# A change to a kernel

A Trainium2 kernel in raw Bass. Each change is traced through the code before it is run; then its result is given, and at the end why.

## The inputs

From the reference program:

~~~python
D_MODEL = 1024
BATCH = 1
SEQ = 1024
DEPTH = 1
NORM_EPS = 1e-6
RWKV_HEAD = 64
RWKV_HEADS = 8
RWKV_DIM = RWKV_HEADS * RWKV_HEAD
DECAY_LORA = 64
ICLR_LORA = 64
GATE_LORA = 160
GN_EPS = 64e-5
MLA_HEADS = 8
Q_LORA = 256
KV_LORA = 128
NOPE_DIM = 64
ROPE_DIM = 32
V_DIM = 64
ROPE_THETA = 10000.0
Q_BLOCK = 128
D_FF = 4 * D_MODEL
RWKV_SIZES = (RWKV_DIM, RWKV_DIM, RWKV_DIM, DECAY_LORA, ICLR_LORA, GATE_LORA)
RWKV_COLS = 3 * RWKV_DIM + DECAY_LORA + ICLR_LORA + GATE_LORA
IN_SIZES = (RWKV_COLS, Q_LORA, KV_LORA, ROPE_DIM, D_MODEL, D_MODEL)
IN_COLS = RWKV_COLS + Q_LORA + KV_LORA + ROPE_DIM + 2 * D_MODEL
kernel_name = 'hybrid_rwkv7_mla_gated_block'
_drawn_inputs = setup_inputs
def setup_inputs(seed: int = 0) -> dict:
    key = jax.random.key(seed)
    ks = jax.random.split(key, 32)
    f32 = jnp.float32
    L = DEPTH
    def nrm(k, shape, scale):
        return jax.random.normal(k, shape, f32) * scale
    def gain(k, shape):
        return 1.0 + 0.05 * jax.random.normal(k, shape, f32)
    return {
        'x': jax.random.normal(ks[0], (BATCH, SEQ, D_MODEL), f32),
        'positions': jnp.broadcast_to(jnp.arange(SEQ, dtype=jnp.int32)[None, :], (BATCH, SEQ)),
        'norm_mix': gain(ks[1], (L, D_MODEL)),
        'w_in': nrm(ks[2], (L, D_MODEL, IN_COLS), D_MODEL ** -0.5),
        'mu_shift': jax.random.uniform(ks[3], (L, RWKV_COLS), f32, 0.0, 1.0),
        'w0': jax.random.uniform(ks[4], (L, RWKV_DIM), f32, -6.0, 1.0),
        'w_up': nrm(ks[5], (L, DECAY_LORA, RWKV_DIM), 0.5 * DECAY_LORA ** -0.5),
        'a0': nrm(ks[6], (L, RWKV_DIM), 0.5),
        'a_up': nrm(ks[7], (L, ICLR_LORA, RWKV_DIM), 0.5 * ICLR_LORA ** -0.5),
        'g_up': nrm(ks[8], (L, GATE_LORA, RWKV_DIM), GATE_LORA ** -0.5),
        'k_k': 0.85 + 0.05 * jax.random.normal(ks[9], (L, RWKV_DIM), f32),
        'k_a': gain(ks[10], (L, RWKV_DIM)),
        'r_k': nrm(ks[11], (L, RWKV_HEADS, RWKV_HEAD), 0.1),
        'ln_w': gain(ks[12], (L, RWKV_DIM)),
        'ln_b': nrm(ks[13], (L, RWKV_DIM), 0.02),
        'w_o_rwkv': nrm(ks[14], (L, RWKV_DIM, D_MODEL), RWKV_DIM ** -0.5),
        'q_norm': gain(ks[15], (L, Q_LORA)),
        'w_uq': nrm(ks[16], (L, Q_LORA, MLA_HEADS * (NOPE_DIM + ROPE_DIM)), Q_LORA ** -0.5),
        'kv_norm': gain(ks[17], (L, KV_LORA)),
        'w_ukv': nrm(ks[18], (L, KV_LORA, MLA_HEADS * (NOPE_DIM + V_DIM)), KV_LORA ** -0.5),
        'w_o_mla': nrm(ks[19], (L, MLA_HEADS * V_DIM, D_MODEL), (MLA_HEADS * V_DIM) ** -0.5),
        'w_out': nrm(ks[20], (L, D_MODEL, D_MODEL), D_MODEL ** -0.5),
        'norm_ffn': gain(ks[21], (L, D_MODEL)),
        'w_ff_up': nrm(ks[22], (L, D_MODEL, D_FF), D_MODEL ** -0.5),
        'w_ff_down': nrm(ks[23], (L, D_FF, D_MODEL), D_FF ** -0.5),
        'norm_final': gain(ks[24], (D_MODEL,)),
    }
def setup_inputs(seed=0):
    import zlib
    import numpy as np
    out = dict(_drawn_inputs(seed))
    spreads = {}
    factors = {'w_up': 7.22,
     'k_k': 29.616,
     'k_a': 3.076,
     'ln_w': 17.054,
     'ln_b': 40.959,
     'q_norm': 8.0,
     'kv_norm': 8.0,
     'norm_ffn': 3.563,
     'r_k': 3.512}
    for name, (base, spread) in spreads.items():
        noise = np.random.default_rng([zlib.crc32(name.encode()), seed]).standard_normal(out[name].shape)
        drawn = base * np.exp(spread * noise) if base else spread * noise
        out[name] = jnp.asarray(drawn.astype(out[name].dtype))
    for name, factor in factors.items():
        out[name] = (out[name] * factor).astype(out[name].dtype)
    return out
~~~

## The kernel

This version passes the check below. Parts that the changes do not touch are left out, as marked.

~~~python
import numpy as np
import concourse.bass as bass
from concourse import mybir
from contextlib import ExitStack
F32, F32R, I32 = mybir.dt.float32, mybir.dt.float32r, mybir.dt.int32
ALU = mybir.AluOpType
ACT = mybir.ActivationFunctionType
AXX = mybir.AxisListType.X
P = 128
T, D, FF = 1024, 1024, 4096
NT, KD, NF = T // P, D // P, FF // P
HALF = 512
NH = 8
RH = 64
RD = NH * RH
RC = RD // P
# ... lines 17 to 23 left out
CH = 64
NC = T // CH
BL = 32
# ... lines 27 to 65 left out
BANKS = (2, 6, 7, 4, 5, 3, 0, 1)
def evacuated_act(n):
    return sum(kind in "qk" or kind == "v" and j % 2 == 0 for kind, _, j in OUTS[:n + 1])
# ... lines 69 to 74 stand in the diff
def halves(u):
    return 1 if u // NH < 4 else 2
# ... lines 77 to 84 left out
        self.sem, self.base, self.n = sem, 0, 0
# ... lines 86 to 90 left out
        self.outer, self.per = self.base + self.n, per
# ... lines 92 to 97 left out
        self.sem, self.start = sem, start
# ... lines 99 to 127 left out
NS = NG // 2
ND = len(DOWN) * NS
def down_loads(s):
    return sum(1 + sum(at is not None for at in DOWN[t // NS][1:3]) for t in range(s % 2, s + 1, 2))
# ... lines 132 to 137 left out
def program(nc, a, out):
    ctx = ExitStack()
    top = {}
    def place(at_kb, *tensors):
        with ExitStack() as here:
            if at_kb:
                here.enter_context(nc.sbuf_tensor(f"gap{len(top)}", [P, int(at_kb * KB)], F32))
            got = [here.enter_context(nc.sbuf_tensor(n, s, t)) for n, s, t in tensors]
        used = at_kb + sum(int(np.prod(s[1:])) for _, s, _ in tensors) / KB
        top[tensors[0][0]] = used
        assert used <= 207, (tensors[0][0], used)
        return got
    def sem(name):
        return ctx.enter_context(nc.semaphore(name))
    with ctx:
        (ident, vcol, vrow, bones, small, cneg, cmask, cosv, sinv, kr, rope_t,
         lam, sbon, psums, bsel) = place(
# ... lines 155 to 158 left out
            ("lam", [P, RC, NC], F32), ("sbon", [P, NT, RC, 2], F32), ("psums", [P, 2, NT * NH], F32),
# ... lines 160 to 192 left out
        zdif, zw, iclr, kk, rn, cum, einv, edec, ar, zk, bT = place(
            107.25, ("zdif", [P, T], F32), ("zw", [P, T], F32), ("iclr", [P, T], F32), ("kk", [P, T], F32),
            ("rn", [P, T], F32), ("cum", [P, T], F32), ("einv", [P, T], F32), ("edec", [P, NC, CH + 1], F32),
            ("ar", [P, RC, 2, T], F32), ("zk", [P, RC, T], F32), ("bT", [P, RC, T], F32))
        wau = cmask[:].rearrange("p a b -> p (a b)")
        lcs = rope_t[:].rearrange("p a h j -> p (a h j)")
        lst, = place(203.3125, ("lst", [P, NT * 2 * BL], F32))
# ... lines 200 to 210 stand in the diff
        assert top["mq_even"] <= 91 and top["tt"] <= 139.3125 and top["zdif"] == 203.3125
        mq = (mq_even, mq_odd)
# ... lines 213 to 255 left out
        for w, at in (("A11", 179), ("A22", 183), ("A12", 59), ("S3", 63), ("S2", 67), ("S1", 187), ("S4", 191)):
            split[w] = place(at, (f"{w}_hi", [P, 4, P], F32R), (f"{w}_lo", [P, 4, P], F32R))
        c1, = place(71, ("c1", [P, 2, HALF], F32))
# ... lines 259 to 275 left out
        z_raw = [place(at, (f"z_raw{n}", [P, 2, HALF], F32))[0] for n, at in enumerate((107, 111, 119, 123))]
# ... lines 277 to 290 left out
        ps = [ctx.enter_context(nc.psum_tensor(f"bank{i}", [P, 512], F32)) for i in range(8)]
# ... lines 292 to 324 left out
        s_rs = sem("q_rope_summed")
# ... lines 326 to 386 left out
        s_iba = sem("inverse_blocks_evacuated_act")
        s_ibd = sem("inverse_blocks_evacuated_dve")
        s_wm = sem("mv_product")
        s_we = sem("mv_evacuated")
        s_twm = sem("solved_mv_product")
# ... lines 392 to 398 stand in the diff
        s_st = sem("state_ready")
        s_ym = sem("y_product")
        s_yc = sem("y_centered")
# ... lines 402 to 409 left out
        s_yt = sem("yT_evacuated")
# ... lines 411 to 451 left out
        dch, ach, pch = Chain(sem("dve_chain")), Chain(sem("act_chain")), Chain(sem("pool_chain"))
# ... lines 453 to 458 left out
        def uq_parts(dst, src):
# ... lines 460 to 463 left out
            return [(rope[:, :, 0], by_group[:, :, :, NOPE:QH]),
# ... lines 465 to 472 stand in the diff
            return slice(CH * (m ^ h), CH * (m ^ h) + CH)
        def by_pair(x):
            return x.rearrange("p (q h v) -> p q h v", h=2, v=RH)
# ... lines 476 to 481 left out
        with nc.Block() as block:
            @block.sync
            def _(sp):
# ... lines 485 to 489 left out
                for name, rows, w in VROWS[4:]:
                    r0 = VAT[name]
                    src = a["r_k"][0].rearrange("(r q) k -> r (q k)", r=rows) if name == "r_k" else a[name][0].rearrange("(r w) -> r w", w=P)
                    sp.dma_start(vrow[r0:r0 + rows, 0:w], src).then_inc(s_vec, 16)
# ... lines 494 to 503 left out
                def store_chunk(w):
# ... lines 505 to 508 left out
                    elif n == NRC - 2:
# ... lines 510 to 512 left out
                    elif n == NRC - 1:
# ... lines 514 to 517 left out
                    elif 2 * RC <= n < 3 * RC:
# ... lines 519 to 530 left out
                sp.dma_start(kT[NOPE:QH, 1:NH, :], kT[NOPE:QH, 0:1, :].to_broadcast([ROPE, NH - 1, T])).then_inc(s_rd, 16)
                sp.wait_ge(s_eg, 16)
                for k in range(4):
                    g, j = k // 2, k % 2
                    sp.wait_ge(s_rs, k + 1)
# ... lines 536 to 601 left out
                sp.wait_ge(s_pj, 2 * NW)
                sp.wait_ge(s_ibm, 2 * RC)
# ... lines 604 to 610 stand in the diff
                def load_wo(n, b):
                    for w in range(2):
# ... lines 613 to 616 left out
                sp.wait_ge(s_iba, 2 * RC)
                sp.wait_ge(s_ibd, 2 * RC)
# ... lines 619 to 625 stand in the diff
                for h in range(2):
                    sp.wait_ge(s_m[h], 2 * NT)
# ... lines 628 to 630 left out
                sp.wait_ge(s_ym, NT - 2)
# ... lines 632 to 636 left out
                sp.wait_ge(s_ym, NT)
# ... lines 638 to 752 left out
            def _(pool):
                pch(pool, nc.gpsimd.memset(small[:, 250:251], NORM_EPS))
                pch(pool, nc.gpsimd.memset(ident[:], 0.0))
# ... lines 756 to 760 left out
                pch(pool, nc.gpsimd.memset(cneg[:], 0.0))
                nc.gpsimd.affine_select(out=cneg[:], in_=cneg[:], compare_op=ALU.is_ge, fill=NEG, base=0,
                                        pattern=[[-1, P]], channel_multiplier=1).then_inc(s_cst2, 1)
                def rotate(x1, x2, o1, o2, cos, sin, t):
# ... lines 765 to 767 left out
                    pch(pool, nc.gpsimd.tensor_tensor(t[3], x1, sin, ALU.mult))
# ... lines 769 to 772 left out
                nc.gpsimd.tensor_scalar(cosn[:], cosv[:].unsqueeze(2).to_broadcast([P, NT, NH, 16]), 1.0, 0.0, ALU.mult, ALU.add)
                for w, sign in enumerate((-1.0, 1.0)):
                    ins = nc.gpsimd.tensor_scalar(sinn[:, :, :, w, :], sinv[:].unsqueeze(2).to_broadcast([P, NT, NH // 2, 16]),
# ... lines 776 to 782 left out
                for k in range(4):
# ... lines 784 to 787 left out
                    nc.gpsimd.tensor_tensor(qr[:, j, :], rp_cos[:], rp_sin[:], ALU.add).then_inc(s_rs, 1)
# ... lines 789 to 803 left out
                pch(pool, nc.gpsimd.memset(cmask[:, 1, :], 1.0))
                for w, base in ((0, -1), (1, 0)):
                    pch(pool, nc.gpsimd.affine_select(out=cmask[:, 1, w * P:(w + 1) * P], in_=cmask[:, 1, w * P:(w + 1) * P],
                                                      compare_op=ALU.is_ge, fill=0.0, base=base, pattern=[[1, P]],
                                                      channel_multiplier=-1))
                for r in (0, CH):
                    for w, kind in enumerate((1, 0, 1)):
                        ins = nc.gpsimd.tensor_scalar(cm3[r:r + CH, w * CH:(w + 1) * CH], cmask[r:r + CH, 1, kind * P + r:kind * P + r + CH],
                                                      1.0, 0.0, ALU.mult, ALU.add)
                        if (r, w) != (CH, 2):
                            pch(pool, ins)
# ... lines 815 to 817 left out
                pch(pool, nc.gpsimd.memset(xs[:], 0.0))
                nc.gpsimd.memset(xs[:].rearrange("p b s t -> p b (s t)")[:, :, 0:BL * BL:BL + 1], 1.0).then_inc(s_x0, 1)
                pool.wait_ge(s_x0, 1)
                pool.wait_ge(s_xst, 32)
                nc.gpsimd.memset(tt[:], 0.0).then_inc(s_z0z, 1)
# ... lines 823 to 829 stand in the diff
                pool.wait_ge(s_ls, 48 * RC)
# ... lines 831 to 847 stand in the diff
                        for h in range(2):
                            v0 = slice(h * RH, (h + 1) * RH)
                            ins = nc.gpsimd.tensor_scalar(bonus(i)[:, c * P + h * RH:c * P + (h + 1) * RH], nat[:, i % 3, c, 3, v0],
# ... lines 851 to 853 left out
                    nc.gpsimd.tensor_tensor(bonus(i), bonus(i), lnb[:], ALU.add).then_inc(s_bv, 1)
                    pool.wait_ge(s_bv, i + 1)
                def finish_y(i):
                    y = yc[:, i % 3, :]
                    pool.wait_ge(s_yn, i + 1)
                    pch(pool, nc.gpsimd.tensor_tensor(y, y, lnw[:], ALU.mult))
                    nc.gpsimd.tensor_tensor(y, y, bonus(i), ALU.add).then_inc(s_pn, 1)
                    pool.wait_ge(s_pn, i + 1)
# ... lines 862 to 868 stand in the diff
                            pool.wait_ge(s_m[h], 2 * NT)
                        make_bonus(NT - 2)
                    if i >= 2:
# ... lines 872 to 879 stand in the diff
                    nc.gpsimd.tensor_tensor(b11r[:, :, sl], t2r[:, :, sl], b11r[:, :, sl], ALU.subtract).then_inc(s_tp.sem, 1)
# ... lines 881 to 889 left out
            def _(act):
# ... lines 891 to 910 left out
                for name, rows, w in VROWS[:4]:
                    r0 = VAT[name]
                    if name == "mu_tail":
                        for q in range(TAIL_STORES):
                            act.dma_start(vrow[r0:r0 + rows, q * w:(q + 1) * w],
                                          a["mu_shift"][0:1, RWKV_COLS - w:RWKV_COLS]).then_inc(s_vec, 16)
                        continue
                    src = a["mu_shift"][0, 0:rows * P] if name == "mu" else a[name][0]
                    act.dma_start(vrow[r0:r0 + rows, 0:w], src.rearrange("(r w) -> r w", w=P)).then_inc(s_vec, 16)
# ... lines 920 to 1002 left out
                def evac_fill(n, g, bank, func):
                    act.wait_ge(s_cp, NT + 3 + 2 * n + g)
                    act.wait_ge(s_wcl, KD + 2 + n)
                    nc.scalar.activation(fz[:, g * HALF:(g + 1) * HALF], ps[bank][:], func).then_inc(s_ce, 1)
# ... lines 1007 to 1110 left out
                def inverse_first(c):
                    act.wait_ge(s_ibm, c + 1)
                    nc.scalar.activation(xg[0:BL, 16 * c:16 * c + 16, :], ps[4 + c][0:BL, :].rearrange("p (n t) -> p n t", t=BL),
                                         ACT.Copy).then_inc(s_iba, 1)
                def inverse_second(c):
                    act.wait_ge(s_ibm, RC + c + 1)
                    nc.scalar.activation(tt[0:BL, 16 * c:16 * c + 16, BL:CH], ps[4 + c][0:BL, :].rearrange("p (n t) -> p n t", t=BL),
                                         ACT.Copy).then_inc(s_iba, 1)
# ... lines 1119 to 1146 left out
                def nat_evac(i, c):
                    act.wait_ge(s_tn, RC * i + c + 1)
                    if i >= 3:
                        act.wait_ge(s_ym, i - 2)
                        act.wait_ge(s_nv, i - 2)
                    nc.scalar.activation(nat[:, i % 3, c], ps[0][:].rearrange("p (w v) -> p w v", v=P), ACT.Copy).then_inc(s_nat, 1)
                def w_evac(i, hs):
                    n = 2 * i + hs
                    act.wait_ge(s_wm, n + 1)
                    to = by_pair(wv[:, n % 2, :])
                    src = [ps[3 + h][:, 0:P].rearrange("p (q v) -> p q v", v=RH) for h in range(2)]
                    nc.scalar.activation(to[:, :, 0], src[0], ACT.Copy)
                    for m in range(2):
                        ins = nc.scalar.activation(to[turned(0, m), :, 1], src[1][turned(1, m)], ACT.Copy)
                    ins.then_inc(s_we, 1)
                def tw_evac(i, hs):
                    n = 2 * i + hs
                    act.wait_ge(s_twm, n + 1)
                    if i >= 2:
                        act.wait_ge(s_us, 2 * (i - 1))
                    for h in range(2):
                        ins = nc.scalar.activation(by_pair(taw[:, i % 2, hs * 256:(hs + 1) * 256])[:, :, h],
                                                   ps[3 + h][:, P:2 * P].rearrange("p (q v) -> p q v", v=RH), ACT.Copy)
                    ins.then_inc(s_tw, 1)
                def tat_evac(i, hs):
                    act.wait_ge(s_tam, 2 * i + hs + 1)
                    if i >= 2:
                        act.wait_ge(s_us, 2 * (i - 1))
                    for m in range(2):
                        nc.scalar.activation(tat[:, i % 2, m, 2 * hs:2 * hs + 2], ps[1 + m][:, 384:512].rearrange("p (c t) -> p c t", t=CH),
                                             ACT.Copy).then_inc(s_tat, 1)
                def square_y(i):
                    act.wait_ge(s_yc, i + 1)
                    if i:
                        act.wait_ge(s_ysr, i)
                    nc.scalar.activation(ysq[:], yc[:, i % 3, :], ACT.Square).then_inc(s_ysq, 1)
# ... lines 1183 to 1185 left out
                def evac_y(i):
                    act.wait_ge(s_ytm, i + 1)
                    nc.scalar.activation(vT[:, i, :, :], ps[yT_bank(i)][:].rearrange("p (c t) -> p c t", t=P), ACT.Copy).then_inc(s_yt, 1)
# ... lines 1189 to 1195 stand in the diff
                        act.wait_ge(s_gup, 64)
                        nc.scalar.activation(gupt_hi[TW:2 * TW, :], gupt_in[TW:2 * TW, :], ACT.Copy).then_inc(s_zh, 1)
                    elif n == 1:
                        nc.scalar.activation(gup0_hi[:], gup0[:, 0:RD - P], ACT.Copy)
                        nc.scalar.activation(gup0_last[:], gup0[:, RD - P:RD], ACT.Copy).then_inc(s_zh, 1)
# ... lines 1201 to 1210 stand in the diff
                        o_high(0)
                        o_high(1)
# ... lines 1213 to 1217 left out
                    if j < NT:
                        nat_evac(j, 2)
# ... lines 1220 to 1225 left out
                        root_y(i - 2)
                    if j < NT:
# ... lines 1228 to 1233 stand in the diff
                def g_evac(n):
                    act.wait_ge(s_gm, n + 1)
# ... lines 1236 to 1370 left out
                def copy_c1(g):
# ... lines 1372 to 1374 left out
                    nc.scalar.activation(c1[:, g % 2, :], ps[g % 2][:], ACT.Copy).then_inc(s_c1, 1)
# ... lines 1376 to 1489 left out
            def _(dve):
# ... lines 1491 to 1609 left out
                for n, (kind, g, j) in enumerate(OUTS):
                    sl, bank = slice(g * HALF, (g + 1) * HALF), ps[BANKS[n % 8]]
# ... lines 1612 to 1614 left out
                    if kind == "x":
                        if 2 * g + j:
                            dve.wait_ge(s_rs, 2 * g + j)
                        nc.vector.tensor_tensor(rp_cos[:], bank[:], cosT[:, sl], ALU.mult).then_inc(s_qd, 1)
                    elif kind == "rot":
                        nc.vector.tensor_tensor(rp_sin[:], bank[:], sinT[:, sl], ALU.mult).then_inc(s_qd, 1)
                    elif kind == "v":
                        nc.vector.tensor_copy(vm[:, j, :], bank[:]).then_inc(s_qd, 1)
                    else:
                        nc.vector.tensor_copy((qT if kind == "q" else kT)[0:NOPE, 2 * j + 1, sl], bank[NOPE:P, :]).then_inc(s_qd, 1)
# ... lines 1625 to 1685 left out
                def shift(w):
                    n, slot = WINDOWS[w][1], w % 2
                    to = (ar[:, n, 1, :] if n < RC else zk[:, n - RC, :] if n < 2 * RC else zw[:] if n == 3 * RC else zdif[:])
# ... lines 1689 to 1727 left out
                def scale_ab(c):
# ... lines 1729 to 1736 left out
                    nc.vector.scalar_tensor_tensor(kk[:], ar[:, c, 1, :], col("r_k", c), zk[:, c, :], ALU.mult, ALU.mult).then_inc(s_rk, 1)
# ... lines 1738 to 1762 left out
                def inverse_first(c):
                    dve.wait_ge(s_ibm, c + 1)
                    nc.vector.tensor_copy(xg[CH:CH + BL, 16 * c:16 * c + 16, :],
                                          ps[4 + c][CH:CH + BL, :].rearrange("p (n t) -> p n t", t=BL)).then_inc(s_ibd, 1)
                def inverse_second(c):
                    dve.wait_ge(s_ibm, RC + c + 1)
                    nc.vector.tensor_copy(tt[CH:CH + BL, 16 * c:16 * c + 16, BL:CH],
                                          ps[4 + c][CH:CH + BL, :].rearrange("p (n t) -> p n t", t=BL)).then_inc(s_ibd, 1)
                def invert(r0, r1):
# ... lines 1772 to 1774 left out
                    for r in range(r0, r1):
                        cols, rows = r + 1, BL - 1 - r
                        shape = [P, 2, cols, rows]
                        prod = xprod[:, :, 0:cols * rows].rearrange("p b (s t) -> p b s t", t=rows)
                        later = xs[:, :, 0:cols, r + 1:BL]
                        dch(dve, nc.vector.tensor_tensor(prod, lp[:, :, r + 1:BL, r].unsqueeze(2).to_broadcast(shape),
                                                         xs[:, :, 0:cols, r:r + 1].to_broadcast(shape), ALU.mult))
# ... lines 1782 to 1834 left out
                def mask(i, hs):
                    for h in range(2):
                        dve.wait_ge(s_pr[h], 2 * i + hs + 1)
                        if i >= 3:
                            dve.wait_ge(s_ym, i - 2)
                        nc.vector.tensor_tensor(mq[h][:, i % 3, 2 * hs:2 * hs + 2].rearrange("p c w t -> p c (w t)"),
                                                ps[1 + h][:, 0:384].rearrange("p (c q) -> p c q", c=2),
                                                cm3.unsqueeze(1).to_broadcast([P, 2, 3 * CH]), ALU.mult).then_inc(s_m[h], 1)
                def u_add(n):
# ... lines 1844 to 1846 left out
                    if i >= 2:
                        dve.wait_ge(s_ym, i - 1)
                    for h in range(2):
                        ins = nc.vector.tensor_tensor(by_pair(usb[:, i % 2, :])[r:r + CH, :, h], ps[5 + h][r:r + CH, 0:256].rearrange("p (c v) -> p c v", v=RH),
                                                      by_pair(taw[:, i % 2, :])[turned(h, n % 2), :, h], ALU.add)
                    ins.then_inc(s_us, 1)
# ... lines 1853 to 1872 stand in the diff
                    dve.wait_ge(s_ysr, i + 1)
                    nc.vector.tensor_scalar(small[:, 40:48], small[:, 56:64], 1.0 / RH, GN_EPS, ALU.mult, ALU.add).then_inc(s_yv, 1)
                def y_scale(i):
                    dve.wait_ge(s_yr, i + 1)
                    inv_root(small[:, 64:72], small[:, 48:56], small[:, 40:48], small[:, 72:80])
                    y = yc[:, i % 3, :].rearrange("p (h v) -> p h v", v=RH)
                    nc.vector.tensor_tensor(y, y, small[:, 64:72].unsqueeze(2).to_broadcast([P, NH, RH]), ALU.mult).then_inc(s_yn, 1)
                def finish_y(i):
# ... lines 1881 to 1883 left out
                    dch(dve, nc.vector.tensor_tensor(yc[:, i % 3, :], yc[:, i % 3, :], lnw[:], ALU.mult))
                    nc.vector.tensor_tensor(yc[:, i % 3, :], yc[:, i % 3, :], bonus_last[:, i - (NT - 2), :], ALU.add).then_inc(s_pn, 1)
# ... lines 1886 to 1930 left out
                def y_gated(g, c):
                    dve.wait_ge(s_ge, RC * g + c + 1)
                    dve.wait_ge(s_yt, NT // 2 * (g + 1))
# ... lines 1934 to 2051 left out
                def sums_low(dst, raw, at):
                    for k in range(4):
                        dve.wait_ge(*s_hTh(at + k + 1))
# ... lines 2055 to 2062 left out
                def weight_sum(w, g):
                    ua, ub = up_a[g % 2], up_b[g % 2]
                    at = ("S1", "S2", "S3", "S4").index(w)
# ... lines 2066 to 2080 left out
                def block11(g):
# ... lines 2082 to 2086 left out
                    nc.vector.tensor_tensor(f11[:, g % 2, :], c1[:, g % 2, :], ps[(4, 5)[g] if g < 2 else 7][:], ALU.add).then_inc(s_add, 1)
                def v_sum(g):
# ... lines 2089 to 2094 left out
                    nc.vector.tensor_tensor(vsum[:], c1[:, g % 2, :], ps[2][:], ALU.add).then_inc(s_add, 1)
# ... lines 2096 to 2276 left out
            def _(pe):
# ... lines 2278 to 2292 left out
                def project_c(i, k0=0, k1=KD):
                    if i >= 2 and k0 == 0:
                        pe.wait_ge(s_ce, i - 1)
                    tok = slice(i * P, (i + 1) * P)
# ... lines 2297 to 2339 left out
                def project(n):
                    kind, g, j = OUTS[n]
                    bank = ps[BANKS[n % 8]]
# ... lines 2343 to 2350 left out
                    if kind == "v":
                        tok = slice(j * P, (j + 1) * P)
# ... lines 2353 to 2429 left out
                def fill(bank, g, j0, j1):
                    for j in range(j0, j1):
                        k = j // 3
                        st, mv = ((fw_hi, uT[0]), (fw_lo, uT[0]), (fw_hi, uT[1]))[j % 3]
# ... lines 2434 to 2525 left out
                def l_products(c):
# ... lines 2527 to 2529 left out
                    for i in range(NT):
                        for h, m in ((0, 0), (1, 1), (0, 1), (1, 0)):
                            rows, tok = slice(64 * h, 64 * h + 64), slice(i * P + CH * m, i * P + CH * m + CH)
# ... lines 2533 to 2536 left out
                def inverse_first():
                    pe.wait_ge(s_zz, 16 * 8)
                    pe.wait_ge(*s_bn(1))
                    for n in range(NT * NH):
                        for m in range(2):
                            rows = slice(CH * m, CH * m + CH)
# ... lines 2543 to 2546 left out
                def inverse_second():
                    for n in range(NT * NH):
                        if n % 16 == 0:
                            pe.wait_ge(s_iba, n // 16 + 1)
                            pe.wait_ge(s_ibd, n // 16 + 1)
                        for m in range(2):
                            rows = slice(CH * m, CH * m + CH)
# ... lines 2554 to 2578 left out
                def naturals(i, c):
                    tok = slice(i * P, (i + 1) * P)
                    if i or c:
                        pe.wait_ge(s_nat, RC * i + c)
                    if i == NT // 2 and c == 0:
                        pe.wait_ge(s_v, 32 * RC)
                    for w, src in enumerate((ar[:, c, 0, tok], bT[:, c, tok], zk[:, c, tok], vT[:, i, c, :])):
                        ins = nc.tensor.transpose(ps[0][:, w * P:(w + 1) * P], src, ident[:])
                    ins.then_inc(s_tn, 1)
                def products(i, hs):
                    if i and hs == 0:
                        pe.wait_ge(s_tat, 4 * i)
                    for h in range(2):
                        if i or hs:
                            pe.wait_ge(s_m[h], 2 * i + hs)
                    for q in range(2):
                        c = 2 * hs + q
                        for h, m in tiles:
                            rows, tok = slice(64 * h, 64 * h + 64), slice(i * P + CH * m, i * P + CH * m + CH)
                            nc.tensor.matmul(ps[1 + h][CH * m:CH * m + CH, q * 192:q * 192 + CH], bT[rows, c, tok], ar[rows, c, 1, tok],
                                             start=True, stop=True)
                        for h, m in tiles:
                            rows, tok = slice(64 * h, 64 * h + 64), slice(i * P + CH * m, i * P + CH * m + CH)
                            ins = nc.tensor.matmul(ps[1 + h][CH * m:CH * m + CH, q * 192 + CH:q * 192 + 3 * CH], zk[rows, c, tok],
                                                   ar[rows, c, :, tok], start=True, stop=True)
                            if q == 1 and m == 1 - h:
                                ins.then_inc(s_pr[h], 1)
                def mv(i, hs):
                    pe.wait_ge(s_nat, RC * i + 2 * hs + 2)
                    for h in range(2):
                        pe.wait_ge(s_m[h], 2 * i + hs + 1)
                    if i or hs:
                        pe.wait_ge(s_tw, 2 * i + hs)
                    for q in range(2):
                        for h in range(2):
                            for m in range(2):
                                rows = slice(CH * m, CH * m + CH)
                                ins = nc.tensor.matmul(ps[3 + h][turned(h, m), q * RH:(q + 1) * RH],
                                                       mq[h][rows, i % 3, 2 * hs + q, 1, :],
                                                       nat[rows, i % 3, 2 * hs + q, 3, h * RH:(h + 1) * RH], start=True, stop=True)
                    ins.then_inc(s_wm, 1)
                def solve_mv(i, hs):
                    pe.wait_ge(s_we, 2 * i + hs + 1)
                    for q in range(2):
                        for h in range(2):
                            for m in range(2):
                                rows, v0 = slice(CH * m, CH * m + CH), (2 * q + h) * RH
                                ins = nc.tensor.matmul(ps[3 + h][turned(h, m), P + q * RH:P + (q + 1) * RH], tt[rows, 16 * (2 * hs + q) + 2 * i + h, :],
                                                       wv[rows, (2 * i + hs) % 2, v0:v0 + RH], start=True, stop=True)
                    ins.then_inc(s_twm, 1)
                def solve_a(i, hs):
                    pe.wait_ge(s_nat, RC * i + 2 * hs + 2)
                    for h in range(2):
                        pe.wait_ge(s_m[h], 2 * i + 2)
                    if i or hs:
                        pe.wait_ge(s_tat, 2 * (2 * i + hs))
                    for c in (2 * hs, 2 * hs + 1):
                        for m, h in tiles:
                            rows, o = slice(CH * m, CH * m + CH), 384 + (c % 2) * CH
                            ins = nc.tensor.matmul(ps[1 + m][64 * h:64 * h + 64, o:o + CH],
                                                   nat[rows, i % 3, c, 0, h * RH:(h + 1) * RH], tt[rows, 16 * c + 2 * i + h, :],
                                                   start=True, stop=True)
                    ins.then_inc(s_tam, 1)
                def u_product(n):
                    i, m = n // 2, n % 2
                    pe.wait_ge(s_tat, 4 * (i + 1))
# ... lines 2645 to 2655 stand in the diff
                    pe.wait_ge(s_us, n + 1)
                    for c in range(RC):
                        for w in range(2):
                            for h in range(2):
                                o = ps[5][64 * h:64 * h + 64, 256 + c * RH:256 + (c + 1) * RH]
                                v0 = slice(h * RH, (h + 1) * RH)
                                if w == 0:
                                    nc.tensor.matmul(o, nat[r:r + CH, i % 3, c, 2, v0], nat[r:r + CH, i % 3, c, 3, v0],
                                                     start=True, stop=False)
                                else:
                                    ins = nc.tensor.matmul(o, nat[r:r + CH, i % 3, c, 1, v0],
# ... lines 2667 to 2696 stand in the diff
                        pe.wait_ge(s_yc, i + 2)
                        if i:
                            pe.wait_ge(s_yt, i)
                    else:
                        pe.wait_ge(s_yt, i - 1)
# ... lines 2702 to 2704 left out
                    for c in range(RC):
                        ins = nc.tensor.transpose(ps[yT_bank(i)][:, c * P:(c + 1) * P], yc[:, i % 3, c * P:(c + 1) * P], ident[:])
# ... lines 2707 to 2757 stand in the diff
                    c, sl = n % RC, slice((n // RC) * HALF, (n // RC + 1) * HALF)
                    hi = gup0_hi[:, c * P:(c + 1) * P] if c < RC - 1 else gup0_last[:]
                    lo = gup0_lo[:, c * P:(c + 1) * P]
                    if n == RC:
# ... lines 2762 to 2767 stand in the diff
                    nc.tensor.matmul(ps[g_bank(n)][:], gupt[0:NS3, c * P:(c + 1) * P], sgt_r[0:NS3, sl],
                                     start=False, stop=True).then_inc(s_gm, 1)
# ... lines 2770 to 2785 left out
                pe.wait_ge(s_yc, NT)
                for b in range(2):
                    pe.wait_ge(s_ul, 3 + b + 1)
                    for g in range(2):
                        if b == 0:
                            pe.wait_ge(s_ge, 5 + g)
                        elif g == 0:
# ... lines 2793 to 2796 left out
                pe.wait_ge(s_yt, NT)
# ... lines 2798 to 2803 left out
                def transpose_h(i):
# ... lines 2805 to 2808 left out
                    elif i >= 6:
# ... lines 2810 to 2855 left out
                def pair(g, par, n, first, more, rows=None):
# ... lines 2857 to 2860 left out
                    if rows is not None:
                        pe.wait_ge(*s_hTl(rows))
# ... lines 2863 to 2915 left out
                for q in range(len(DOWN) - 1):
# ... lines 2917 to 2922 left out
                    at = [down_splits(NS * q + g - 1) + 2 for g in range(NS)]
# ... lines 2924 to 2957 left out
~~~

## The check

Each version is built for the chip and then run in the instruction-level simulator with its race detector on. The run must end, and the outputs must be finite and agree with the reference within bounds. A version can fail by a data race, a semaphore race, a deadlock, NaN or inf, wrong values, a read of memory that it has not written, or a refusal by the build. The simulator fills memory that was never written with NaN and refuses most reads of bytes that still belong to an earlier tile.

## Change 1, to the kernel above

~~~diff
--- before.py
+++ after.py
@@ -69,6 +69,7 @@
 def evacuated_dve(n):
     return TABLES + sum(kind != "v" or j % 2 == 1 for kind, _, j in OUTS[:n + 1])
 FILL_UNITS = 16
+STATES = 6
 INV_FREQ = (1.0 / (np.float32(10000.0) ** (np.arange(ROPE // 2, dtype=np.float32) * np.float32(2.0 / ROPE)))).astype(np.float32)
 ROUND_MAGIC = 1.5 * 2.0 ** 23
 TWO_PI = (6.28125, 0.0019350051879882812, 3.01991598e-07)
@@ -200,11 +201,11 @@
         lp, xs, xprod, zt = place(111.25, ("lp", [P, 2, BL, BL], F32), ("xs", [P, 2, BL, BL], F32), ("xprod", [P, 2, 256], F32),
                                   ("zt", [P, BL, BL], F32))
         tt, zl, xg = place(107.25, ("tt", [P, NT * NH, CH], F32), ("zl", [P, NT * NH, BL], F32), ("xg", [P, NT * NH, BL], F32))
-        (mq_even, mq_odd, ysq, lnw, lnb, nat, yc, taw, tat, statebd, state, usb, wv, bonus_odd) = place(
+        (mq_even, mq_odd, ysq, lnw, lnb, nat, yc, taw, tat, state, usb, wv, bonus_odd) = place(
             11, ("mq_even", [P, 3, RC, 3, CH], F32), ("mq_odd", [P, 3, RC, 3, CH], F32), ("ysq", [P, RD], F32),
             ("lnw", [P, RD], F32), ("lnb", [P, RD], F32), ("nat", [P, 3, RC, 4, P], F32), ("yc", [P, 3, RD], F32),
             ("taw", [P, 2, RD], F32), ("tat", [P, 2, 2, RC, CH], F32),
-            ("statebd", [P, 4, RC, P], F32), ("state", [P, 2, RC, RH], F32),
+            ("state", [P, STATES, RC, RH], F32),
             ("usb", [P, 2, RD], F32), ("wv", [P, 2, 256], F32), ("bonus_odd", [P, RD], F32))
         stmp, = place(9.75, ("stmp", [P, RC, RH], F32))
         vT, = place(91, ("vT", [P, NT, RC, P], F32))
@@ -392,7 +393,7 @@
         s_tw = sem("solved_mv_evacuated")
         s_tam = sem("solved_a_product")
         s_tat = sem("solved_a_evacuated")
-        s_sbd = sem("state_block_diagonal")
+        s_yst = sem("y_state_terms")
         s_um = sem("u_product")
         s_us = sem("u_ready")
         s_sm = sem("state_product")
@@ -465,8 +466,9 @@
                     (rope[:, :, 1, :, 0:half], by_group[:, :, :, NOPE + half:QH]),
                     (rope[:, :, 1, :, half:ROPE], by_group[:, :, :, NOPE:NOPE + half]),
                     (dst[:, 2 * 2 * P:].rearrange("p (h c) -> p h c", c=NOPE), heads[:, :, 0:NOPE])]
-        def y_bank(i):
-            return 6 if i == NT - 1 else 7
+        def y_part(i, h):
+            bank, o = ((6, 0), (5, 0))[h] if i == NT - 1 else ((7, 0), (4, 0))[h] if i == NT - 2 else ((7, 0), (6, 256))[h]
+            return ps[bank][:, o:o + 256]
         def g_bank(n):
             return (1, 3, 4, 5)[n % 4]
         def turned(h, m):
@@ -604,7 +606,7 @@
                 sp.wait_ge(s_gs[0], 16 * stored_gates(NW - 1 - (NW - 1) % 2))
                 sp.wait_ge(s_gs[1], 16 * stored_gates(NW - 1 - NW % 2))
                 load_v(NT // 2, NT)
-                sp.wait_ge(s_tam, 1)
+                sp.wait_ge(s_tam, 2)
                 sp.dma_start(lnw[:], a["ln_w"][0:1, :].partition_broadcast(P)).then_inc(s_ln, 16)
                 sp.dma_start(lnb[:], a["ln_b"][0:1, :].partition_broadcast(P)).then_inc(s_ln, 16)
                 wo_d = [a[n][0].rearrange("(k p) n -> p k n", p=P) for n in ("w_o_rwkv", "w_o_mla")]
@@ -619,7 +621,7 @@
                 sp.dma_start(gup0[:], a["g_up"][0][0:P, :]).then_inc(s_gup, 16)
                 for r in range(3):
                     sp.dma_start(gupt_in[r * TW:(r + 1) * TW, :], a["g_up"][0][P:LORA_G, :]).then_inc(s_gup, 16)
-                sp.wait_ge(s_tam, 2)
+                sp.wait_ge(s_tam, 4)
                 sp.wait_ge(s_zl, 3)
                 sp.dma_start(oraw[:], o_dram[:]).then_inc(s_or, 16)
                 sp.wait_ge(s_nat, RC * NT)
@@ -823,7 +825,6 @@
                 nc.gpsimd.memset(xg[:], 0.0).then_inc(s_z0z, 1)
                 pool.wait_ge(s_z0z, 2)
                 pool.wait_ge(s_pj, 2 * NW)
-                pch(pool, nc.gpsimd.memset(statebd[:], 0.0))
                 nc.gpsimd.memset(state[:, 0], 0.0).then_inc(s_st, 1)
                 pool.wait_ge(s_st, 1)
                 pool.wait_ge(s_ln, 32)
@@ -831,17 +832,6 @@
                 pool.wait_ge(*s_bn(1))
                 def bonus(i):
                     return bonus_last[:, i - (NT - 2), :] if i >= NT - 2 else bonus_odd[:] if i % 2 else rope_t[:].rearrange("p a h j -> p (a h j)")
-                def spread_state(k):
-                    pool.wait_ge(s_st, k + 1)
-                    if k >= 4:
-                        pool.wait_ge(s_ym, (k - 4) // 2 + 1)
-                    for h in range(2):
-                        r = slice(64 * h, 64 * h + 64)
-                        ins = nc.gpsimd.tensor_scalar(statebd[r, k % 4, :, r], state[r, k % 2, :, :], 1.0, 0.0, ALU.mult, ALU.add)
-                        if h == 0:
-                            pch(pool, ins)
-                    ins.then_inc(s_sbd, 1)
-                    pool.wait_ge(s_sbd, k)
                 def make_bonus(i):
                     pool.wait_ge(s_nat, RC * (i + 1))
                     for c in range(RC):
@@ -862,7 +852,6 @@
                 for i in range(NT):
                     if 1 <= i < NT - 1:
                         make_bonus(i - 1)
-                    spread_state(2 * i + 1)
                     if i == NT - 1:
                         pool.wait_ge(s_nat, RC * NT)
                         for h in range(2):
@@ -872,8 +861,6 @@
                         finish_y(i - 2)
                     if i == NT - 1:
                         make_bonus(NT - 1)
-                    if i + 1 < NT:
-                        spread_state(2 * i + 2)
                 for j in range(3):
                     sl = slice(j * P, (j + 1) * P)
                     pool.wait_ge(*s_ts(2 * j + 2))
@@ -1189,7 +1176,7 @@
                 def o_high(c):
                     act.wait_ge(s_or, 16)
                     if c == 0:
-                        act.wait_ge(s_tam, NT)
+                        act.wait_ge(s_tam, 2 * NT)
                     nc.scalar.activation(oin[0][:, c, :], oraw[:, c, :], ACT.Copy).then_inc(s_wch, 1)
                 def round_gup(n):
                     if n == 0:
@@ -1201,10 +1188,10 @@
                     else:
                         nc.scalar.activation(gupt[0:TW, :], gupt_in[0:TW, :], ACT.Copy)
                         nc.scalar.activation(gupt[2 * TW:NS3, :], gupt_in[2 * TW:NS3, :], ACT.Copy).then_inc(s_zh, 1)
+                nat_evac(0, 0)
                 for i in range(-1, NT):
                     j = i + 1
                     if j < NT:
-                        nat_evac(j, 0)
                         nat_evac(j, 1)
                         w_evac(j, 0)
                     if i == NT - 1:
@@ -1228,6 +1215,8 @@
                         nat_evac(j, 3)
                         w_evac(j, 1)
                         tat_evac(j, 1)
+                        if j + 1 < NT:
+                            nat_evac(j + 1, 0)
                         tw_evac(j, 1)
                     if 0 <= i < 3:
                         round_gup(i)
@@ -1853,20 +1842,26 @@
                 def state_update(n):
                     dve.wait_ge(s_sm, n + 1)
                     dch(dve, nc.vector.tensor_tensor(stmp[:], ps[5][:, 256:512].rearrange("p (c v) -> p c v", v=RH),
-                                                     state[:, n % 2], ALU.add))
-                    if n >= 2:
-                        dve.wait_ge(s_sbd, n - 1)
-                    nc.vector.tensor_tensor(state[:, (n + 1) % 2], stmp[:], lam[:, :, n:n + 1].to_broadcast([P, RC, RH]),
+                                                     state[:, n % STATES], ALU.add))
+                    if n + 1 >= STATES:
+                        dve.wait_ge(s_ym, (n + 1 - STATES) // 2 + 1)
+                    nc.vector.tensor_tensor(state[:, (n + 1) % STATES], stmp[:], lam[:, :, n:n + 1].to_broadcast([P, RC, RH]),
                                             ALU.mult).then_inc(s_st, 1)
                 def y_center(i):
                     dve.wait_ge(s_ym, i + 1)
-                    y3 = ps[y_bank(i)][:].rearrange("p (h v) -> p h v", v=RH)
-                    dch(dve, nc.vector.tensor_reduce(small[:, 32:40], y3, AXX, ALU.add))
+                    y = [y_part(i, h).rearrange("p (c v) -> p c v", v=RH) for h in range(2)]
+                    nc.vector.tensor_reduce(small[:, 32:36], y[0], AXX, ALU.add)
+                    dch(dve, nc.vector.tensor_reduce(small[:, 36:40], y[1], AXX, ALU.add))
                     dch(dve, nc.vector.tensor_scalar(small[:, 32:40], small[:, 32:40], 1.0 / RH, None, ALU.mult))
                     if i >= 3:
                         dve.wait_ge(s_ytm, i - 2)
-                    nc.vector.tensor_tensor(yc[:, i % 3, :].rearrange("p (h v) -> p h v", v=RH), y3,
-                                            small[:, 32:40].unsqueeze(2).to_broadcast([P, NH, RH]), ALU.subtract).then_inc(s_yc, 1)
+                    to = yc[:, i % 3, :].rearrange("p (c h v) -> p c h v", h=2, v=RH)
+                    nc.vector.tensor_tensor(to[:, :, 0], y[0], small[:, 32:36].unsqueeze(2).to_broadcast([P, RC, RH]), ALU.subtract)
+                    for m in range(2):
+                        at = turned(1, m)
+                        ins = nc.vector.tensor_tensor(to[turned(0, m), :, 1], y[1][at],
+                                                      small[at, 36:40].unsqueeze(2).to_broadcast([CH, RC, RH]), ALU.subtract)
+                    ins.then_inc(s_yc, 1)
                 def y_var(i):
                     dve.wait_ge(s_ysq, i + 1)
                     nc.vector.tensor_reduce(small[:, 56:64], ysq[:].rearrange("p (h v) -> p h v", v=RH), AXX, ALU.add).then_inc(s_ysr, 1)
@@ -2645,11 +2640,13 @@
                     pe.wait_ge(s_st, n + 1)
                     if n:
                         pe.wait_ge(s_us, n)
+                    if m and i >= 2:
+                        pe.wait_ge(s_yc, i - 1)
                     for c in range(RC):
                         for h in range(2):
                             rows = slice(64 * h, 64 * h + 64)
                             ins = nc.tensor.matmul(ps[5 + h][CH * m:CH * m + CH, c * RH:(c + 1) * RH], tat[rows, i % 2, m, c, :],
-                                                   state[rows, n % 2, c, :], start=True, stop=True)
+                                                   state[rows, n % STATES, c, :], start=True, stop=True)
                     ins.then_inc(s_um, 1)
                 def state_product(n):
                     i, r = n // 2, CH * (n % 2)
@@ -2667,30 +2664,36 @@
                                                            usb[r:r + CH, i % 2, c * P + h * RH:c * P + (h + 1) * RH],
                                                            start=False, stop=True)
                     ins.then_inc(s_sm, 1)
-                def y_product(i, c0, c1):
-                    yb = ps[y_bank(i)]
-                    if c0 == 0:
-                        pe.wait_ge(s_us, 2 * i + 2)
-                        pe.wait_ge(s_sbd, 2 * i + 1)
-                        if 1 <= i < NT - 1:
-                            pe.wait_ge(s_yc, i)
-                        if 2 <= i < NT - 1:
-                            pe.wait_ge(s_yt, min(i - 1, NT - 4))
-                    for c in range(c0, c1):
+                def y_state(i):
+                    pe.wait_ge(s_us, 2 * i + 2 if i == NT - 1 else 2 * i + 3 if i == NT - 2 else 2 * i + 4)
+                    pe.wait_ge(s_st, 2 * i + 2)
+                    if 1 <= i < NT - 1:
+                        pe.wait_ge(s_yc, i)
+                    if 2 <= i < NT - 1:
+                        pe.wait_ge(s_yt, min(i - 1, NT - 4))
+                    for b in range(0, RC, 2):
                         for m in range(2):
-                            r = CH * m
-                            nc.tensor.matmul(yb[r:r + CH, c * P:(c + 1) * P], ar[:, c, 1, i * P + r:i * P + r + CH],
-                                             statebd[:, (2 * i + m) % 4, c, :], start=(c == c0), stop=False, skip_group_check=True)
-                    for c in range(c0, c1):
+                            for c in (b, b + 1):
+                                for h in range(2):
+                                    rows, tok = slice(64 * h, 64 * h + 64), slice(i * P + CH * m, i * P + CH * m + CH)
+                                    ins = nc.tensor.matmul(y_part(i, h)[turned(h, m), c * RH:(c + 1) * RH], ar[rows, c, 1, tok],
+                                                           state[rows, (2 * i + m) % STATES, c, :], start=(c == 0), stop=False,
+                                                           skip_group_check=True)
+                    ins.then_inc(s_yst, 1)
+                def y_product(i):
+                    pe.wait_ge(s_us, 2 * i + 2)
+                    pe.wait_ge(s_yst, i + 1)
+                    for c in range(RC):
                         for w in range(2):
                             for h in range(2):
                                 o = slice(c * P + h * RH, c * P + (h + 1) * RH)
-                                for r in (0, CH):
+                                for m in range(2):
+                                    r = CH * m
                                     moved = usb[r:r + CH, i % 2, o] if w else nat[r:r + CH, i % 3, c, 3, h * RH:(h + 1) * RH]
-                                    ins = nc.tensor.matmul(yb[r:r + CH, o], mq[h][r:r + CH, i % 3, c, 0 if w else 2, :], moved,
+                                    ins = nc.tensor.matmul(y_part(i, h)[turned(h, m), c * RH:(c + 1) * RH],
+                                                           mq[h][r:r + CH, i % 3, c, 0 if w else 2, :], moved,
                                                            start=False, stop=(w == 1), skip_group_check=True)
-                    if c1 == RC:
-                        ins.then_inc(s_ym, 1)
+                    ins.then_inc(s_ym, 1)
                 def transpose_y(i):
                     pe.wait_ge(s_pn, i + 1)
                     if i < NT - 4:
@@ -2707,51 +2710,47 @@
                     ins.then_inc(s_ytm, 1)
                 pe.wait_ge(s_v, 16 * RC)
                 pe.wait_ge(s_ze, 2 * NW)
+                naturals(0, 0)
                 for i in range(-1, NT - 1):
                     j = i + 1
                     if i >= 0:
                         u_product(2 * i)
-                    if j < NT:
-                        naturals(j, 0)
-                        products(j, 0)
-                    if 0 <= i:
+                    products(j, 0)
+                    if i >= 0:
                         state_product(2 * i)
-                    if j < NT:
-                        naturals(j, 1)
-                        products(j, 1)
-                        mv(j, 0)
+                    naturals(j, 1)
+                    products(j, 1)
+                    mv(j, 0)
                     if i >= 0:
                         u_product(2 * i + 1)
-                    if j < NT:
-                        naturals(j, 2)
+                    naturals(j, 2)
                     if i >= 3:
                         transpose_y(i - 3)
-                    if j < NT:
-                        if j == 0:
-                            pe.wait_ge(s_iba, RC + RC)
-                            pe.wait_ge(s_ibd, RC + RC)
-                        solve_a(j, 0)
-                        solve_mv(j, 0)
-                    if i >= 0 and j < NT:
+                    if j == 0:
+                        pe.wait_ge(s_iba, RC + RC)
+                        pe.wait_ge(s_ibd, RC + RC)
+                    solve_a(j, 0)
+                    solve_mv(j, 0)
+                    if i >= 0:
                         state_product(2 * i + 1)
-                    if j < NT:
-                        naturals(j, 3)
                     if i >= 1:
-                        y_product(i - 1, 0, 3)
-                    if j < NT:
-                        mv(j, 1)
-                        solve_a(j, 1)
+                        y_state(i - 1)
+                    naturals(j, 3)
                     if i >= 1:
-                        y_product(i - 1, 3, RC)
-                    if j < NT:
-                        solve_mv(j, 1)
+                        y_product(i - 1)
+                    mv(j, 1)
+                    solve_a(j, 1)
+                    if j + 1 < NT:
+                        naturals(j + 1, 0)
+                    solve_mv(j, 1)
                 u_product(2 * NT - 2)
                 state_product(2 * NT - 2)
-                y_product(NT - 2, 0, 2)
+                y_state(NT - 2)
                 u_product(2 * NT - 1)
-                y_product(NT - 2, 2, RC)
+                y_product(NT - 2)
+                y_state(NT - 1)
                 transpose_y(NT - 4)
-                y_product(NT - 1, 0, RC)
+                y_product(NT - 1)
                 pe.wait_ge(s_zh, 6)
                 pe.wait_ge(s_zl, 4)
                 for n in range(2 * RC):
@@ -2762,6 +2761,8 @@
                         transpose_y(NT - 3)
                     if n >= 4:
                         pe.wait_ge(s_ge, n - 3)
+                    elif n >= 2:
+                        pe.wait_ge(s_yc, NT - 3 + n)
                     nc.tensor.matmul(ps[g_bank(n)][:], hi, sg_r[:, 0, sl], start=True, stop=False)
                     nc.tensor.matmul(ps[g_bank(n)][:], lo, sg_r[:, 0, sl], start=False, stop=False)
                     nc.tensor.matmul(ps[g_bank(n)][:], hi, sg_r[:, 1, sl], start=False, stop=False)
~~~

### Trace

1. Hunks in order.
- `STATES = 6`.
- `statebd` is removed and `state` grows from 2 to 6 slots. The group shrinks by 8 KiB − 4 KiB = 4 KiB, so `state`, `usb`, `wv` and `bonus_odd` move.
- `s_sbd` is replaced by `s_yst`.
- `y_part(i,h)` gives 256-column halves: (7,0)/(6,256) normally, (7,0)/(4,0) for i=6, (6,0)/(5,0) for i=7.
- SP waits `s_tam` 1→2 and 2→4. The ACT wait goes from `NT` to `2*NT`.
- Pool: the `statebd` memset and `spread_state` are removed.
- ACT: `nat_evac(j+1,0)` moves ahead of `tw_evac(j,1)`.
- DVE: `state_update` works modulo 6 with an `s_ym` wait; `y_center` is split per h.
- PE: `u_product` gains an `s_yc` wait; `y_state` and `y_product` are new; the loop is reordered; g matmuls n=2,3 wait on `s_yc`.

2. `s_tam` counts. `solve_a(i, hs)` increments once per call, and `tat_evac` waits `2*i+hs+1`, so the total is 16. The old waits 1, 2 and `NT` look like leftovers of one increment per tile. The new `2*NT` = 16 equals the total and comes from `solve_a(7,1)`, which has no dependence on `o_high`. The `lnw` load after `s_tam` 2 feeds only Pool (`s_ln`, 32), first needed by PE at `transpose_y(0)`, i=3. All three waits are reachable and stricter.

3. `state` slots. Update n writes slot (n+1)%6. At n=5 it overwrites slot 0 (state 0), read by `y_state(0)`, and waits `s_ym` 1. At n=6 it overwrites slot 1 and waits 1//2+1 = 1. At n=14 it overwrites slot 3 (state 9, tile 4) and waits 9//2+1 = 5. Is the wait reachable? `y_product(0)` is issued in trip i=1, and `state_product(5)` in trip i=2. Readers: `y_state(i)` waits `s_st` 2i+2, which is the memset plus updates 0..2i, so states up to 2i+1 exist. For i=7 this is 16 = 1 + 15 updates, and `state_product(14)` is the last call. Slots 1..5 are each written by an update before being read.

4. Removed Pool waits: `s_st`, `s_ym`, `s_sbd`. `make_bonus` keeps its `s_nat` wait, and `finish_y` its `s_yn` wait. Can `make_bonus(i)` now overwrite the bonus buffer of tile i−2? In trip i Pool runs `make_bonus(i-1)`, then `finish_y(i-2)`. `finish_y(i-3)` ended the previous trip with `pool.wait_ge(s_pn, i+1)`, which orders the reuse. `state[:,0]`'s memset still follows `pool.wait_ge(s_pj, 2*NW)`. What `state` and `usb` alias at their shifted addresses is in lines left out.

5. Banks 6 and 5 in the loop. `y_state(i-1)` in trip i waits `s_us` 2(i−1)+4 = 2i+2, so `u_add(2i+1)` has finished reading `ps[5]` and `ps[6]` before PE writes `ps[6][:,256:512]`. That value follows `u_product(2i+1)`, issued earlier in the trip. Overwriting y(i−2) is covered by `s_yc` ≥ i−1.
Can `u_product` write `ps[6][:,0:256]` while `y_center` reads the other half? The Trainium skill, PSUM — Partial Sum Buffer, states that disjoint columns of one bank × quadrant still collide. y(k) is complete in trip k+1, and `y_center(k)` runs after that.
- `u_product(2k+5)` (m=1, i=k+2) waits `s_yc` ≥ i−1 = k+1, so `y_center(k)` is done.
- `u_product(2k+4)` (m=0) has no such wait, only `s_tat` 4k+12, `s_st` 2k+5 and `s_us` 2k+4. The later m=1 wait implies that `y_center(k)` sits on DVE after `u_add(2k+4)`, which itself waits for that product; the old `transpose_y` wait `s_yc, i+2` fits this placement. The DVE loop order (lines 1886–1930) is left out, so the ordering is not confirmed.
- The reverse case: `u_product(2k+4)` has `start=True` and clears bank 6's bits after y(k) is complete. Data stays, and no later accumulation needs those bits.

6. Written-bits in `y_state`. The order is b, m, c, h, with `start=(c == 0)`. For h=0: b=0, m=0, c=0 starts partitions 0–63; c=1 finds cleared bits and overwrites; m=1, c=0 starts 64–127, different quadrants. b=2 overwrites cleared columns. For h=1, `turned` swaps the halves and the pattern repeats. `y_product` then adds where the bits are set. Does a start hit these banks in between? In the loop only `naturals(j,3)` intervenes, on bank 0. For i=6 (banks 7, 4), `u_product(15)` intervenes on banks 5 and 6, harmless. For i=7 (banks 6, 5), `transpose_y(4)` intervenes; `yT_bank` is left out.

7. Row tiles. In `y_state` rows follow h and banks follow h, so each bank is written from one row tile. In `y_product` rows follow m. For h=0, m=0, row tile 0 writes bank 7 partitions 0–63, which `y_state` wrote from row tile 0. For m=1, row tile 64 writes partitions 64–127, written earlier from row tile 0. `pe.wait_ge(s_yst, i + 1)` orders that change of row tile. Within `y_product` each bank × quadrant has a single row tile. In bank 6, `u_product` (row tile 64) and `y_state` h=1 (row tile 64) agree. The next `u_product(2i+2)` writes bank 6 partitions 0–63 from row tile 64, the same tile that `y_product` h=1, m=1 used there. `u_product` m=1 on partitions 64–127 follows `s_yc`.

8. Values and operands. `ar[rows,c,1,tok]` is [64,64] and `state[rows,…,c,:]` is [64,64], both starting at 64h; this equals the block-diagonal product for head (c,h). In `y_center`, `small[:,36:40]` lies on turned partitions, matching `y[1][at]`. The output `to[turned(0,m)]` restores token rows, with one PSUM input and one SBUF input. The first reduce lacks `dch`, but the second reduce's increment comes later on the FIFO queue before the scale reads 32:40, and the columns are disjoint.

9. Tail. `y_state(6)` waits `s_us` 15 and writes bank 4, whose last reader is `tw_evac(7,1)`. `u_add(14)` reads `taw` across both hs, so it must follow `s_tw` 16; that wait is in lines 1844–1846, left out. `y_state(7)` waits `s_us` 16 and writes `ps[5][:,0:256]`; `s_st` 16 puts `state_update(14)`'s read of bank 5 before it. Bank 6 columns 256:512 hold y(5). Is `y_center(5)` finished? `u_product(15)` waited `s_yc` ≥ 6, which closes it. g banks are 1, 3, 4, 5: n=2 waits `s_yc` 7 (y(6) in bank 4) and n=3 waits 8 (y(7) in bank 5). n=6,7 follow in queue order.

10. Moved `naturals(j+1,0)`. It waits `s_nat` 4(j+1), from `nat_evac(j,3)`. On ACT, `nat_evac(j+1,0)` waits `s_ym` ≥ j−1 and `s_nv` ≥ j−1. `y_product(i-1)` in the same trip gives `s_ym` = i = j−1, issued before. `s_nv` ≥ j−1 needs `make_bonus(j-2)`, which needs `s_nat` 4(j−1) and the preceding `finish_y(j-4)`, both earlier; for j=2 it needs `s_ln`, issued after `s_tam` 2. `solve_mv(j,1)` waits only `s_we`, incremented before. For i=4 the `s_v` wait arrives a little earlier, and its load follows SP waits from the prior phase. The `s_tn` and `s_nat` order stays c=0..3, with no cycle.

11. Weighing. No certain fault appears in the printed lines. The riskiest new access is sharing bank 6 between `u_product` and y's h=1 half. It is closed by `pe.wait_ge(s_yc, i - 1)` and `s_us` 2i+4, except for the m=0 case, which depends on the unseen DVE order. A possible race there ranks first, then `yT_bank` in the tail. A pass is forecast.

Verdict before the run: it passes the check (chance of passing: 66 in 100).

### Result

The version passed the check. It also gave the right result on a Trainium2 chip.

## Why change 1 passed

A near version failed with a data race:

~~~text
PsumBankConflict: PSUM bank conflict (core 0): PE WRITE(bank7) and the earlier PE WRITE(bank7) both use PSUM bank 7, partitions 64-95, and nothing orders them: the earlier instruction is PE instruction #3424 and engine PE is only synchronized with PE instructions through #3377. PSUM collision: two Tensor Engine matmuls from different row tiles (stationary operands at SBUF partitions 0 and 64, tiling mode 64x64) write the same PSUM bank quadrant (partitions 64-127 and 64-127) without ordering. The PE array runs different row tiles of one tiling mode concurrently; on trn2 this is NRT error 1004 (PSUM_COLLISION) at 4 or more fp32 columns per matmul and silently wrong sums at 1-2 columns.
[cut]
~~~

From that version to this one:

~~~diff
--- before.py
+++ after.py
@@ -394,5 +394,5 @@
         s_tam = sem("solved_a_product")
         s_tat = sem("solved_a_evacuated")
-        s_rs = sem("y_state_terms")
+        s_yst = sem("y_state_terms")
         s_um = sem("u_product")
         s_us = sem("u_ready")
@@ -2680,8 +2680,8 @@
                                                            state[rows, (2 * i + m) % STATES, c, :], start=(c == 0), stop=False,
                                                            skip_group_check=True)
-                    ins.then_inc(s_rs, 1)
+                    ins.then_inc(s_yst, 1)
                 def y_product(i):
                     pe.wait_ge(s_us, 2 * i + 2)
-                    pe.wait_ge(s_rs, i + 1)
+                    pe.wait_ge(s_yst, i + 1)
                     for c in range(RC):
                         for w in range(2):
~~~

The most fragile place is the handover from `y_state` to `y_product`. In `y_state` the stationary operand `ar[rows, c, 1, tok]` follows h, so bank 7, partitions 64-127 (h=0, m=1), is written from SBUF partition 0. In `y_product` the stationary `mq[h][r:r + CH, ...]` follows m, so those partitions are then written from partition 64. The message and the Trainium skill, "PSUM — Partial Sum Buffer", give the same rule: matmuls from different row tiles of one tiling mode must not write one bank × quadrant unordered. `pe.wait_ge(s_yst, i + 1)` orders them, because only `y_state` raises `s_yst`.

The near version named this semaphore `s_rs`, rebinding the name of `sem("q_rope_summed")`. The four Pool increments `.then_inc(s_rs, 1)` of the rope phase, which SP awaited through `sp.wait_ge(s_rs, k + 1)` and of which DVE awaited the first three through `dve.wait_ge(s_rs, 2 * g + j)`, then land on the same counter. So `pe.wait_ge(s_rs, i + 1)` is met before `y_state(i)` completes. That fits the message: bank 7, stationary operands at partitions 0 and 64, #3424 synchronized only through #3377. The message names no functions; the pair is likely a `y_state` matmul and a `y_product` matmul of tile 0. The old code needed no wait in bank 7: `ar[:, c, 1, ...]` spanned all 128 rows, and each `y_product` quadrant kept one row tile. The version also gave the right result on a chip.

The trace in hindsight. Step 7 decided it: it found the change of row tile on bank 7, partitions 64-127, and named `pe.wait_ge(s_yst, i + 1)`, the wait that the near version lost. One sentence of step 2 is false: the `lnw` load does not feed only Pool, since DVE's `finish_y` also reads `lnw[:]`, and by step 10's own chain through `s_nv` PE depends on `s_ln` already in trip i=2, where `naturals(3, 1)` waits for `nat_evac(3, 0)`, not first at `transpose_y(0)`. The verdict does not turn on it. Left-out lines carried step 4 (aliasing after the shift), step 5 (DVE order for the m=0 `u_product`), step 6 (`yT_bank`), step 9 (the `s_tw` wait in `u_add`) and step 10 (the `s_v` load); step 2's "leftovers" was a guess. The pass with the race detector on settles those doubts for this program, including the bank 6 doubt that step 11 ranked first.

To carry over. When a change makes matmuls of one tiling mode whose stationary operands start at different SBUF partitions write the same PSUM bank × quadrant, check that a PE wait that implies the earlier matmul's completion, or an explicit drain, stands between them. Check also that the new semaphore's Python name is not already bound, since earlier increments under that name meet the wait early.
